# A change to a kernel

A Trainium2 kernel in raw Bass. Each change is traced through the code before it is run; then its result is given, and at the end why.

## The inputs

From the reference program:

~~~python
D_MODEL = 1024
BATCH = 1
SEQ = 512
DEPTH = 2
MEM_LEN = 256
D_FF = 2816
CONV_CH = 256
CONV_W = 31
SC_CH = 256
SC_W = 3
N_HEADS = 8
HEAD_DIM = 64
ATT_W = N_HEADS * HEAD_DIM
IDX_HEADS = 4
IDX_DIM = 64
TOPK_MAX = 256
Q_BLOCK = 128
ROPE_THETA = 10000.0
XA_HEADS = 4
XA_DIM = D_MODEL // XA_HEADS
MIX_W = CONV_CH + SC_CH + ATT_W
SPLIT_SIZES = (CONV_CH, CONV_CH,
               SC_CH, SC_CH, SC_CH,
               ATT_W, ATT_W, ATT_W,
               IDX_HEADS * IDX_DIM, IDX_DIM, IDX_HEADS)
N_IN = sum(SPLIT_SIZES)
SPLIT_POINTS = tuple(int(v) for v in np.cumsum(SPLIT_SIZES)[:-1])
IDX_SCALE = (IDX_HEADS ** -0.5) * (IDX_DIM ** -0.5)
EPS = 1e-6
MLA_HEADS = 4
MLA_NOPE = 128
MLA_ROPE = 64
MLA_V = 128
MLA_Q_RANK = 384
MLA_KV_RANK = 256
MLA_ROPE_BASE = 10000.0
GLA_HEADS = 4
GLA_DK = 32
GLA_DV = 64
GLA_GATE_RANK = 16
GLA_GATE_NORM = 16.0
GLA_CHUNK = 64
RET_HEADS = 4
RET_DK = 32
RET_DV = 64
RET_CHUNK = 64
RET_ROPE_BASE = 10000.0
D_IN = sum(IN_SIZES)
def setup_inputs(seed=0):
    out = dict(first_inputs(seed))
    for name, value in second_inputs(seed + 1).items():
        if name != "x":
            out[name + "_2"] = value
    return out
def setup_inputs(seed=0):
    import zlib
    import numpy as np
    out = dict(_drawn_inputs(seed))
    spreads = {}
    factors = {'ffn1_norm': 3.982,
     'conf_ln_g': 4.667,
     'conf_ln_b': 3.669,
     'xa_norm': 8.0,
     'mem_norm': 8.0,
     'ffn2_norm': 3.561,
     'final_norm': 3.674,
     'mla_q_norm_2': 6.896,
     'mla_out_norm_2': 9.217,
     'gla_b_gate_2': 8.0,
     'gla_out_norm_2': 21.883,
     'ret_out_norm_2': 33.301,
     'ffn_norm_2': 3.228,
     'ffn_conv_b_2': 4.66,
     'final_norm_2': 21.581}
    for name, (base, spread) in spreads.items():
        noise = np.random.default_rng([zlib.crc32(name.encode()), seed]).standard_normal(out[name].shape)
        drawn = base * np.exp(spread * noise) if base else spread * noise
        out[name] = __import__('jax').numpy.asarray(drawn.astype(out[name].dtype))
    for name, factor in factors.items():
        out[name] = (out[name] * factor).astype(out[name].dtype)
    return out
~~~

## The kernel

This version passes the check below. Parts that the changes do not touch are left out, as marked.

~~~python
import numpy as np
import concourse.bass as bass
from concourse import mybir
F32 = mybir.dt.float32
F32R = mybir.dt.float32r
I32 = mybir.dt.int32
U8 = mybir.dt.uint8
ACT = mybir.ActivationFunctionType
ALU = mybir.AluOpType
AXX = mybir.AxisListType.X
P = 128
S = 512
T = S // P
D = 1024
KD = D // P
L = 2
F = 2816
KF = F // P
M = 256
# ... lines 20 to 26 left out
CONVW = 31
# ... lines 28 to 31 left out
NPAR1 = 5 * KD + 2 * CONVW + 3 * 2 + 2 * 3 + KD
NPAR2 = KD + 3 + 2 + 4 + 1 + 2 + 2 + KD + KD
# ... lines 34 to 43 left out
LEAD = 2
FIRST_BLOCK = (0, 4, 7, 9)
# ... lines 46 to 53 left out
        self.sem, self.per_layer, self.lead = sem, per_layer, lead
# ... lines 55 to 59 left out
        self.half = layer * (per_layer // 2) + i + (stack_start + c) // 2
        self.slot = c % 2
def program(nc, x_in, mem_in, pos_in, par1, par2, convpar, consts, masks, gate_w,
            gu1, dn1, widx, mid, gu2, dn2, mix2, up2, dn3, y_out):
    leads = []
    def sig(name, per_layer, lead=0):
        s = Signal(nc.alloc_semaphore(name), per_layer, lead)
        if lead:
            leads.append((s.sem, lead))
        return s
# ... lines 70 to 72 left out
    def place(name, shape, dt=F32, at=None):
        where = top[0] if at is None else at
        t = nc.alloc_sbuf_tensor_at(name, [P] + list(shape), dt, offset=where)
        if at is None:
            top[0] += (int(np.prod(shape)) * (1 if dt == U8 else 4) + 31) // 32 * 32
            assert top[0] <= nc.sbuf_usable_end, (name, top[0], nc.sbuf_usable_end)
        return t
    x = place("x", [KD, S])
    hh_at = top[0]
    hh = place("h_hi", [KD, S], F32R)
    yf_at = top[0]
    hl = place("h_lo", [KD, S], F32R)
# ... lines 85 to 90 left out
    halfcol = place("halfcol", [2])
# ... lines 92 to 99 stand in the diff
    hf = place("scaled", [2, S])
# ... lines 101 to 103 left out
    dg = place("diagonals", [2, 8, P])
# ... lines 105 to 111 stand in the diff
    al = place("act_lo", [KF, S], F32R)
# ... lines 113 to 116 left out
    memn = place("mem_normed", [KD, M])
    sg, af, cv = sq, hf, dg[:, :, :, :].rearrange("p b e c -> p b (e c)")
    gs, rstd_rows = cv[:, :, S:2 * S], ssum
# ... lines 120 to 133 left out
    bias = place("bias", [1280])
# ... lines 135 to 142 left out
    cgate = place("c_gate", [2, S])
    xpad = place("conv_in", [2, CONVW - 1 + S])
    acc = place("conv_acc", [2, S])
# ... lines 146 to 155 left out
    mf = place("mem_scaled", [2, M])
# ... lines 157 to 163 left out
    qx_hi = place("qx_hi", [KD, S], F32R, at=region)
    qx_lo = place("qx_lo", [KD, S], F32R, at=top[0])
# ... lines 166 to 183 left out
    branch_at = top[0]
# ... lines 185 to 203 left out
    cq = place("c_q", [3, S], at=pair_at)
    ckv = place("c_kv", [2, S], at=pair_at + 3 * S * 4)
    lmask = place("lmask", [LEVELS, P], U8)
    zb = place("zb", [2, S])
    cum = place("cum", [S])
    k3 = place("k3", [3, P])
# ... lines 210 to 215 stand in the diff
    qr_hi = place("qr_hi", [2, S], F32R)
# ... lines 217 to 224 left out
    banks = nc.alloc_psum_tensor("banks", [P, 8, S], F32)
    bank = [banks[:, i, :] for i in range(8)]
    class Ring:
        raw_in = [nc.alloc_semaphore("ring_raw_in0"), nc.alloc_semaphore("ring_raw_in1")]
        hi = nc.alloc_semaphore("ring_hi")
        split = nc.alloc_semaphore("ring_split")
        done = nc.alloc_semaphore("ring_done")
    leads += [(Ring.split, LEAD), (Ring.done, LEAD)]
    consts_in = nc.alloc_semaphore("consts_in")
    x_in_sem = nc.alloc_semaphore("x_in_sem")
    setup = nc.alloc_semaphore("setup_done")
    led = nc.alloc_semaphore("lead_given")
# ... lines 237 to 244 stand in the diff
        sum = sig("norm_summed", 0, LEAD)
# ... lines 246 to 250 left out
        hi = sig("norm_hi", 0, LEAD)
        lo = sig("norm_lo", 0, LEAD)
# ... lines 253 to 268 left out
    ffn1norm, mixnorm, xanorm, ffn2norm = [
        Norm(KD, 1 + i, KD * (1 + i), KD * i, KD + KD * scaled, 4, N1, W1) for i, scaled in enumerate((0, 0, 1, 2))]
    finalnorm = Norm(KD, 1 + 4 * L, KD + N1 * L, 0, KD + W1 * L)
    attnorm, cqnorm, cknorm, ffn3norm = [
        Norm(k, 2 + 4 * L + i, 2 * KD + N1 * L + before, N1 * L + before, 2 * KD + W1 * L + before, 4, N2, W2)
        for i, (k, before) in enumerate([(KD, 0), (3, KD), (2, KD + 3), (KD, KD + 5)])]
    endnorm = Norm(KD, 2 + 8 * L, 2 * KD + (N1 + N2) * L, 0, 2 * KD + (W1 + W2) * L)
# ... lines 276 to 279 left out
        conv = sig("ffn_conv", 0)
# ... lines 281 to 322 left out
    ffn1, ffn2, ffn3 = Ffn("ffn1", ffn1norm, 0, 2), Ffn("ffn2", ffn2norm, 1, 2), Ffn("ffn3", ffn3norm, 2 * L, 1)
# ... lines 324 to 339 left out
    ln_y, ya = sig("ln_y", 2), sig("ya", 2)
    scin, scconv, yb_s = sig("sc_in", 2), sig("sc_conv", 10), sig("yb", 2)
    yab_hi, yab_lo = sig("yab_hi", 4), sig("yab_lo", 4)
    out1_x = sig("out1_x", KD, LEAD)
    mscaled, mhi, mlo = sig("mem_scaled", KD), sig("mem_hi", KD, LEAD), sig("mem_lo", KD, LEAD)
    kv_hi, kv_lo = sig("kv_hi", 12), sig("kv_lo", 12, LEAD)
    qx_hi_s, qx_lo_s = sig("qx_hi", KD), sig("qx_lo", KD, LEAD)
    wo_x = sig("wo_x", KD, LEAD)
# ... lines 348 to 353 left out
    gk_dve, gk_act = sig("gk_dve", 4), sig("gk_act", 2)
# ... lines 355 to 365 left out
    hs_dg, hs_bc = sig("hs_dg", KD), sig("hs_bc", KD, LEAD)
# ... lines 367 to 374 stand in the diff
    QN0, KN0, MO0, GB0, GO0, RO0, FN0 = KD, KD + 3, KD + 5, KD + 9, KD + 10, KD + 12, KD + 14
    FIN2 = FN0 + KD
    def f32(ap):
        return ap.bitcast(F32)
# ... lines 379 to 406 left out
        def at(c, i=0):
# ... lines 408 to 437 left out
        def at(c, i=0):
# ... lines 439 to 452 left out
    def norm_act_squares(act, n, l, src, ready, width=S, first=0, end=None):
        for k in range(first, n.k if end is None else end):
            ready(act, k)
            act.wait_ge(n.sum.sem, n.sum(l, max(k - 1, 0)))
            act.activation(sq[:, k % 2, 0:width], src(k), ACT.Square).then_inc(n.sq.sem, 1)
# ... lines 458 to 466 left out
    def norm_dve_sum_tile(v, n, l, k, width=S):
        v.wait_ge(n.sq.sem, n.sq(l, k + 1))
        if k == 0:
            v.tensor_scalar(ssum[:, 0:width], sq[:, 0, 0:width], 1.0, None, ALU.mult).then_inc(n.sum.sem, 1)
        else:
            v.wait_ge(n.sum.sem, n.sum(l, k))
            v.tensor_tensor(ssum[:, 0:width], ssum[:, 0:width], sq[:, k % 2, 0:width], ALU.add)\
                .then_inc(n.sum.sem, 1)
# ... lines 475 to 487 stand in the diff
            .then_inc(n.inv.sem, 1)
        v.wait_ge(n.inv.sem, n.inv(l, 1))
        v.reciprocal(st[:, 1, 0:n.tiles], st[:, 0, 0:n.tiles]).then_inc(n.inv.sem, 1)
    def refine_root(v, root, square, tmp, sem, done):
        v.tensor_tensor(tmp, root, root, ALU.mult).then_inc(sem, 1)
        v.wait_ge(sem, done + 1)
        v.scalar_tensor_tensor(tmp, tmp, -0.5, square, ALU.mult, ALU.mult).then_inc(sem, 1)
        v.wait_ge(sem, done + 2)
        v.scalar_tensor_tensor(root, tmp, 1.5, root, ALU.add, ALU.mult).then_inc(sem, 1)
        v.wait_ge(sem, done + 3)
    def norm_dve_diagonals(v, n, l):
        v.wait_ge(n.rstd.sem, n.rstd(l, 1))
        refine_root(v, st[:, 2, 0:n.tiles], st[:, 0, 0:n.tiles], st[:, 1, 0:n.tiles], n.inv.sem, n.inv(l, 2))
        for t in range(n.tiles):
            last = v.tensor_scalar(dg[:, 0, t, :], ident[:, :], st[:, 2, t:t + 1], None, ALU.mult)
        last.then_inc(n.dg.sem, 1)
    def norm_dve_scale(v, n, l, src, gain, hi_dst, lo_dst, plain_dst=None, width=S, between=None):
        v.wait_ge(n.spread.sem, n.spread(l, 2))
        def lo(k):
            v.wait_ge(n.hi.sem, n.hi(l, k + 1))
            v.tensor_tensor(lo_dst(k), hf[:, k % 2, 0:width], f32(hi_dst(k)), ALU.subtract).then_inc(n.lo.sem, 1)
        for k in range(n.k):
            if plain_dst is None:
                v.wait_ge(n.lo.sem, n.lo(l, max(k - 1, 0)))
            out = hf[:, k % 2, 0:width] if plain_dst is None else plain_dst(k)
            if gain is None:
                v.tensor_tensor(out, src(k), bank[7][:, 0:width], ALU.mult).then_inc(n.scaled.sem, 1)
            else:
                v.scalar_tensor_tensor(out, src(k), gain(k), bank[7][:, 0:width], ALU.mult, ALU.mult)\
                    .then_inc(n.scaled.sem, 1)
            if plain_dst is None and k >= 1:
                lo(k - 1)
            if between is not None:
                between(k)
        if plain_dst is None:
            lo(n.k - 1)
# ... lines 524 to 528 left out
    def norm_pe_spread(pe, n, l):
        pe.wait_ge(n.dg.sem, n.dg(l, 1))
        for t in range(n.tiles):
            mm = pe.matmul(bank[7][:, t * P:(t + 1) * P], ones[:, :], dg[:, 0, t, :], start=True, stop=True)
        mm.then_inc(n.spread.sem, 1)
    def norm_act(act, n, l, src, ready, hi_dst=None, width=S):
# ... lines 535 to 538 left out
    def norm_dve(v, n, l, src, gain, hi_dst=None, lo_dst=None, plain_dst=None, width=S):
        norm_dve_inverse(v, n, l)
        norm_dve_diagonals(v, n, l)
        norm_dve_scale(v, n, l, src, gain, hi_dst, lo_dst, plain_dst, width)
# ... lines 543 to 545 left out
    def x_tile(k):
        return x[:, k, :]
    def hh_tile(k):
        return hh[:, k, :]
    def hl_tile(k):
        return hl[:, k, :]
    def column_tile(pe, ch, out, k_tiles, m_hi, m_lo, first=0, ready=None):
        for k in range(k_tiles):
            if ready is not None:
                ready(k)
            b = (first + k) * P
            mm = mm3(pe, out, wh[:, ch.slot, b:b + P], wl[:, ch.slot, b:b + P], m_hi(k), m_lo(k),
                     k == 0, k == k_tiles - 1)
        return mm
    def landed(pe, ch):
        pe.wait_ge(Ring.split, ch.n + 1 + LEAD)
    def products_done(eng, ch):
        eng.wait_ge(Ring.done, ch.n + 1 + LEAD)
    def ffn_pe(pe, f, l, at):
        def project(part, i, s, first=0):
            ps, freed = ((0, f.gate), (2, f.act))[part]
            ch = at(part, i * 2 + (s + first))
            landed(pe, ch)
# ... lines 569 to 580 stand in the diff
                    project(part, i, s, first=2)
        with pe.Fori(0, KD // 2) as i:
            for s in range(2):
                pe.wait_ge(f.x.sem, f.x(l, i * 2 + (s - 1)))
                for half in range(2):
                    ch = at(2 * KF + half, i * 2 + s)
                    landed(pe, ch)
                    pe.wait_ge(f.act_lo.sem, f.act_lo(l, KH * (half + 1)))
                    for k in range(KH):
                        mm = mm3(pe, bank[4 + s][:, :], wh[:, ch.slot, k * P:(k + 1) * P],
                                 wl[:, ch.slot, k * P:(k + 1) * P], ah[:, KH * half + k, :], al[:, KH * half + k, :],
# ... lines 592 to 602 stand in the diff
                tile = i * 2 + s
# ... lines 604 to 611 stand in the diff
                    act.wait_ge(f.act.sem, f.act(l, i * 2 + (s - 1)))
# ... lines 613 to 624 stand in the diff
        v.tensor_scalar(rstd_rows[:, :], bank[7][:, :], 1.0, None, ALU.mult).then_inc(f.rstd.sem, 1)
        v.wait_ge(f.rstd.sem, f.rstd(l, 1))
        gate(v, 7)
        with v.Fori(0, KF // 2) as i:
            for s in range(2):
                tile = i * 2 + s
                products_done(v, at(0, tile))
                v.tensor_tensor(gs[:, s, :], bank[s][:, :], rstd_rows[:, :], ALU.mult).then_inc(f.gate.sem, 1)
                if conv:
# ... lines 634 to 640 stand in the diff
                products_done(v, at(1, tile))
                v.wait_ge(f.gated.sem, f.gated(l, tile + 1))
                v.wait_ge(f.act_hi.sem, f.act_hi(l, i * 2 + (s - 1)))
                v.tensor_tensor(af[:, s, :], sg[:, s, :], bank[2 + s][:, :], ALU.mult).then_inc(f.act.sem, 1)
                v.wait_ge(f.act_hi.sem, f.act_hi(l, tile + 1))
                v.tensor_tensor(al[:, bass.ds(tile, 1), :], af[:, s, :], f32(ah[:, bass.ds(tile, 1), :]),
                                ALU.subtract).then_inc(f.act_lo.sem, 1)
        def add(d):
# ... lines 649 to 655 stand in the diff
            if s < a.items:
# ... lines 657 to 737 left out
    CONV_TILE, IDX_TILE, SHORT_TILE = 0, 4, 15
# ... lines 739 to 749 left out
        half, mt = (i - 8) // 2, (i - 8) % 2
# ... lines 751 to 755 left out
    def mix1_pe(pe, l):
        norm_pe(pe, mixnorm, l)
        def tile(j, ready=None):
# ... lines 759 to 765 left out
        ch = at1(l)(64)
# ... lines 767 to 832 left out
        for d in range(KD):
# ... lines 834 to 836 left out
            column_tile(pe, ch, bank[d % 2][:, :], KD, hh_tile, hl_tile).then_inc(Ring.done, 1)
    def short_conv(g, l):
        g.wait_ge(evicted.sem, evicted(l, 21))
        g.wait_ge(mixnorm.lo.sem, mixnorm.lo(l, KD))
        for k in range(2):
            g.tensor_tensor(cgate[:, k, :], cgate[:, k, :], bh[:, k, :], ALU.mult).then_inc(scin.sem, 1)
# ... lines 843 to 849 stand in the diff
            first = 4 * lag - 2
            g.wait_ge(scconv.sem, scconv(l, first))
            for k in range(2):
                tap(hf[:, k, :], k, lag)
            for k in range(2):
                g.wait_ge(scconv.sem, scconv(l, first + k + 1))
                g.tensor_tensor(yb[:, k, lag:S], yb[:, k, lag:S], hf[:, k, 0:S - lag], ALU.add)\
                    .then_inc(scconv.sem, 1)
# ... lines 858 to 860 left out
    def xat_pe(pe, l):
# ... lines 862 to 874 left out
        for half in range(2):
# ... lines 876 to 887 left out
        for d in range(KD):
# ... lines 889 to 891 left out
            column_tile(pe, ch, bank[d % 2][:, :], KD, hh_tile, hl_tile,
                        ready=lambda k: pe.wait_ge(xanorm.lo.sem, xanorm.lo(l, k + 1))).then_inc(Ring.done, 1)
# ... lines 894 to 910 left out
        for d in range(KD):
# ... lines 912 to 918 stand in the diff
            products_done(act, mid_chunk(l, tile_chunk(j)))
            rotary = j - IDX_TILE if IDX_TILE <= j < SHORT_TILE else None
            if j < IDX_TILE:
                dst = (aval, asig)[j % 2][:, j // 2, :]
            elif rotary is None:
                dst = (cgate, bh, bgate)[(j - SHORT_TILE) // 2][:, (j - SHORT_TILE) % 2, :]
            elif rotary < 3:
                dst = ix_raw[:, rotary, :]
            else:
                dst = qk_raw[:, rotary - 3, :]
# ... lines 929 to 952 left out
        for k in range(2):
            act.wait_ge(ln_dev.sem, ln_dev(l, k + 1))
            act.activation(sq[:, k, :], acc[:, k, :], ACT.Square).then_inc(ln_sq.sem, 1)
        act.wait_ge(ln_inv.sem, ln_inv(l, 1))
# ... lines 957 to 967 stand in the diff
        act.wait_ge(ya.sem, ya(l, 2))
        for k in range(2):
            act.activation(hh[:, k, :], acc[:, k, :], ACT.Copy).then_inc(yab_hi.sem, 1)
        for k in range(2):
            act.wait_ge(yb_s.sem, yb_s(l, k + 1))
            act.activation(hh[:, 2 + k, :], yb[:, k, :], ACT.Copy).then_inc(yab_hi.sem, 1)
# ... lines 974 to 978 left out
    def xat_act(act, l):
# ... lines 980 to 982 left out
        def ready(a, k):
            if k == KD - 1:
                takes_over(a, mem_w_chunk(l, 1))
                split_hi(a, mem_w_chunk(l, 1))
            a.wait_ge(out1_x.sem, out1_x(l, k + 1))
        norm_act_squares(act, xanorm, l, x_tile, ready)
        def kv(i):
            if i < 8:
                split_hi(act, mem_w_chunk(l, i + 2))
            hi, _, n = kv_parts(i)
# ... lines 993 to 999 left out
        norm_act_hi(act, xanorm, l, hh_tile,
# ... lines 1001 to 1003 left out
        for d in range(KD):
            products_done(act, mid_chunk(l, XQ_CHUNK + d))
# ... lines 1006 to 1012 stand in the diff
        v.tensor_tensor(tmp[:, 0, :], raw_tile, cos, ALU.mult).then_inc(sem, 1)
        ready()
        v.tensor_tensor(tmp[:, 1, :], swapped, sin, ALU.mult).then_inc(sem, 1)
        v.wait_ge(sem, n + 2)
        v.tensor_tensor(tmp[:, 2, :], tmp[:, 0, :], tmp[:, 1, :], ALU.add).then_inc(sem, 1)
        v.wait_ge(sem, n + 3)
        v.tensor_scalar(hi, tmp[:, 2, :], 1.0, None, ALU.mult).then_inc(sem, 1)
# ... lines 1020 to 1026 stand in the diff
            lo = ix_lo[:, j, :] if j < 3 else qk_lo[:, j - 3, :]
# ... lines 1028 to 1030 left out
            rotate(v, raw_tile, swapped, cos1[:, :], sin1[:, :], rt, hi, lo, rope1.sem,
                   rope1(l, 5 * j), lambda: v.wait_ge(swap1[j].sem, swap1[j](l, 64))).then_inc(rope1.sem, 1)
        v.memset(xpad[:, :, 0:CONVW - 1], 0.0).then_inc(glu.sem, 1)
        for k in range(2):
            first = k * (CONVW + 1)
            v.wait_ge(evicted.sem, evicted(l, 2 * k + 2))
# ... lines 1037 to 1046 stand in the diff
                else:
                    v.wait_ge(conv1.sem, conv1(l, first + j - 1))
                    v.scalar_tensor_tensor(part, xpad[:, k, j:j + S], w, part, ALU.mult, ALU.add).then_inc(conv1.sem, 1)
            v.wait_ge(conv1.sem, conv1(l, first + CONVW))
            v.tensor_tensor(acc[:, k, :], acc[:, k, :], rt[:, k, :], ALU.add).then_inc(conv1.sem, 1)
# ... lines 1052 to 1113 left out
        def out_lo(h):
            r = head_rows(h)
            v.wait_ge(dsa.y_hi.sem, dsa.y_hi(l, h + 1))
            v.tensor_tensor(hl[r, 4 + h // 2, :], bank[4 + h % 2][r, :], f32(hh[r, 4 + h // 2, :]), ALU.subtract)\
                .then_inc(dsa.y_lo.sem, 1)
        attention_dve(v, dsa, l, 64 ** -0.5, SCORE_BANKS, dsa_bias, causal_tiles, pt_hi, pt_lo, out_lo)
    def xat_dve(v, l):
        def mem_lo(k):
            v.wait_ge(mhi.sem, mhi(l, k + 1))
# ... lines 1123 to 1129 stand in the diff
        def add_mix(d):
            products_done(v, mid_chunk(l, OUT_CHUNK + d))
            v.tensor_tensor(x[:, d, :], x[:, d, :], bank[d % 2][:, :], ALU.add).then_inc(out1_x.sem, 1)
            if d == KD - 1:
                split_lo(v, mem_w_chunk(l, 1))
        add_tiles(v, add_mix, xanorm, l)
        def kv(i):
            if i < 8:
                split_lo(v, mem_w_chunk(l, i + 2))
            hi, lo, n = kv_parts(i)
            v.wait_ge(kv_hi.sem, kv_hi(l, i + 1))
            v.tensor_tensor(lo, kv_bank(i)[:, 0:n], f32(hi), ALU.subtract).then_inc(kv_lo.sem, 1)
        for i in range(4):
            kv(i)
        norm_dve_inverse(v, xanorm, l)
# ... lines 1145 to 1151 stand in the diff
        for d in range(KD):
            v.wait_ge(qx_hi_s.sem, qx_hi_s(l, d + 1))
            v.tensor_tensor(qx_lo[:, d, :], bank[d % 2][:, :], f32(qx_hi[:, d, :]), ALU.subtract)\
                .then_inc(qx_lo_s.sem, 1)
# ... lines 1156 to 1168 stand in the diff
        return j if j < 11 else j + 4
# ... lines 1170 to 1189 left out
    def mix2_pe(pe, l):
        norm_pe(pe, attnorm, l)
        def tile(j):
# ... lines 1193 to 1195 left out
            column_tile(pe, ch, bank[j % 2][:, :], KD, hh_tile, hl_tile,
                        ready=lambda k: pe.wait_ge(attnorm.lo.sem, attnorm.lo(l, k + 1))).then_inc(Ring.done, 1)
# ... lines 1198 to 1275 left out
        ch = mix2_chunk(l, U_CHUNK + 3)
# ... lines 1277 to 1281 left out
        ch = mix2_chunk(l, U_CHUNK + 4)
# ... lines 1283 to 1328 left out
        for d in range(KD):
# ... lines 1330 to 1336 stand in the diff
        def evict(j):
            products_done(act, mix2_chunk(l, z_chunk(j)))
            dst = (glr[:, :], gqk[:, 0, :], gqk[:, 1, :], rqk[:, 0, :], rqk[:, 1, :], kr_raw[:, :], cq[:, 0, :],
                   cq[:, 1, :], cq[:, 2, :], ckv[:, 0, :], ckv[:, 1, :], gates[:, 0, :], gates[:, 1, :],
                   gates[:, 2, :], gates[:, 3, :])[j]
            act.activation(dst, bank[j % 2][:, :], ACT.Silu if j >= 11 else ACT.Copy).then_inc(z_ev.sem, 1)
# ... lines 1343 to 1396 left out
        for i in range(14):
            products_done(act, u_chunk(l, i))
            dst = qr_raw[:, i - 4, :] if i in (4, 5) else u_parts(i)[0]
# ... lines 1400 to 1409 left out
        for k in range(KD):
            act.wait_ge(hs_tot.sem, hs_tot(l, k - 1))
            act.activation(sq[:, k % 2, :], yf[:, k, :], ACT.Square).then_inc(hs_sq.sem, 1)
        act.wait_ge(hs_inv.sem, hs_inv(l, 1))
        act.activation(st[:, 2, :], st[:, 1, :], ACT.Sqrt).then_inc(hs_rstd.sem, 1)
        for k in range(KD):
            if k < 4:
# ... lines 1417 to 1428 stand in the diff
        v.wait_ge(rswap_s.sem, rswap_s(l, 16 * 8))
# ... lines 1430 to 1442 left out
        v.scalar_tensor_tensor(zb[:, 0, :], zb[:, 0, :], 0.0, zb[:, 1, :], ALU.min, ALU.subtract)\
            .then_inc(gk_dve.sem, 1)
        v.wait_ge(gk_dve.sem, gk_dve(l, 3))
        v.tensor_tensor_scan(cum[:, :], scanmask[:, :], zb[:, 0, :], 0.0, ALU.mult, ALU.add).then_inc(gk_dve.sem, 1)
        norm_dve_sum(v, cqnorm, l)
# ... lines 1448 to 1458 stand in the diff
            v.tensor_tensor(pair[:, b, :, :], score_banks(b), decay[:, c - a, :, :], ALU.mult)\
                .then_inc(ret_at.sem, 1)
        def level(lv):
            if lv < 7:
                size = P >> lv
                blocks = cum[:, :].rearrange("p (n b) -> p n b", b=size)
                middle = blocks[:, :, size // 2 - 1:size // 2].to_broadcast([P, S // size, size])
                v.wait_ge(gk_dve.sem, gk_dve(l, 4))
# ... lines 1467 to 1485 left out
        for a in range(T):
            last = v.memset(pair[:, FIRST_BLOCK[a], :, :], 0.0)
# ... lines 1488 to 1516 left out
        for i in range(14):
            hi, lo = u_parts(i)
# ... lines 1519 to 1535 left out
        def diagonals(k):
            v.wait_ge(hs_bc.sem, hs_bc(l, k - 1))
            for e in range(4 if k < 4 else 8):
                c = 4 * k + e if k < 4 else 16 + 8 * (k - 4) + e
                last = v.tensor_scalar(dg[:, k % 2, e, :], ident[:, :], st[:, 2, c:c + 1], None, ALU.mult)
            last.then_inc(hs_dg.sem, 1)
        def out_gain(k):
            return MO0 + k if k < 4 else GO0 + k - 4
        diagonals(0)
# ... lines 1545 to 1551 stand in the diff
                .then_inc(hs_n.sem, 1)
            v.wait_ge(hs_n.sem, hs_n(l, k + 1))
            if k >= 4:
# ... lines 1555 to 1565 stand in the diff
        return lambda c, i=0: Chunk(0, C1, l, 61 + MIX1_CHUNKS + c, i)
    def ffn3_at(l):
        return lambda c, i=0: Chunk(L * C1, C2, l, MIX2_CHUNKS + c, i)
    CONST_LOADS = 7
    with nc.Block() as block:
        @block.sync
        def _(sp):
            sp.dma_start(rt[:, 1, :].bitcast(I32), pos_in.partition_broadcast(P)).then_inc(consts_in, 16)
            for dst, c0, c1 in ((ident[:, :], *CONST["ident"]), (causal[:, :], *CONST["causal"]),
                                (halfcol[:, :], *CONST["halfcol"]), (cols[:, :], *CONST["cols"])):
                sp.dma_start(dst, consts[:, c0:c1]).then_inc(consts_in, 16)
            for e in range(2):
                c0 = CONST["halves"][0] + e * P
                sp.dma_start(halves[:, e, :], consts[:, c0:c0 + P]).then_inc(consts_in, 16)
            sp.dma_start(memn[:, :, :], mem_in).then_inc(x_in_sem, 16)
# ... lines 1581 to 1594 stand in the diff
                sp.dma_start(decay[:, :, :, :].rearrange("p d h q -> p (d h q)"),
                             consts[:, CONST["decay"][0]:CONST["decay"][1]]).then_inc(tables2_in.sem, 16)
                sp.dma_start(lmask[:, :, :].rearrange("p v q -> p (v q)").bitcast(I32), masks).then_inc(tables2_in.sem, 16)
                sp.dma_start(gw[0:16, :], gate_w[l, :, :]).then_inc(tables2_in.sem, 16)
                stack2_chunks(sp, l, load)
            for k in range(KD):
                sp.wait_ge(endnorm.scaled.sem, endnorm.scaled(0, k + 1))
                sp.dma_start(y_out[:, k, :], x[:, k, :]).then_inc(y_stored, 16)
            sp.wait_ge(y_stored, 16 * KD)
        @block.gpsimd
        def _(g):
# ... lines 1606 to 1612 left out
            for l in range(L):
                stack2_chunks(g, l, split)
        @block.scalar
        def _(act):
            act.wait_ge(led, len(leads))
            for e in range(2):
                act.wait_ge(tab, 17)
# ... lines 1620 to 1641 stand in the diff
            v.memset(ones[:, :], 1.0).then_inc(setup, 1)
# ... lines 1643 to 1654 left out
            for part in TWO_PI_PARTS:
                step(v.scalar_tensor_tensor(ang, turns, -part, ang, ALU.mult, ALU.add))
# ... lines 1657 to 1660 left out
            step(v.tensor_scalar(ang, ang, PI / 2, None, ALU.add))
            step(v.tensor_tensor(ang, ang, over, ALU.add))
            step(v.tensor_scalar(ang, ang, PI, -PI, ALU.min, ALU.max))
# ... lines 1664 to 1690 stand in the diff
            pe.wait_ge(setup, 2)
            pe.wait_ge(consts_in, 16 * CONST_LOADS)
            norm_pe(pe, memnorm, 0)
            for l in range(L):
                ffn_pe(pe, ffn1, l, ffn1_at(l))
                mix1_pe(pe, l)
                xat_pe(pe, l)
                ffn_pe(pe, ffn2, l, ffn2_at(l))
            norm_pe(pe, finalnorm, 0)
            for l in range(L):
                mix2_pe(pe, l)
                ffn_pe(pe, ffn3, l, ffn3_at(l))
            norm_pe(pe, endnorm, 0)
CONST = {}
_at = 0
# ... lines 1706 to 1762 left out
    mid, widx, par1 = [], [], []
# ... lines 1764 to 1775 left out
    mix2, par2, convpar = [], [], []
# ... lines 1777 to 1818 left out
~~~

## The check

Each version is built for the chip and then run in the instruction-level simulator with its race detector on. The run must end, and the outputs must be finite and agree with the reference within bounds. A version can fail by a data race, a semaphore race, a deadlock, NaN or inf, wrong values, a read of memory that it has not written, or a refusal by the build. The simulator fills memory that was never written with NaN and refuses most reads of bytes that still belong to an earlier tile.

## Change 1, to the kernel above

~~~diff
--- before.py
+++ after.py
@@ -92,8 +92,8 @@
     ident = place("ident", [P])
     causal = place("causal", [S])
     cols = place("cols", [4])
-    p1 = place("params1", [NPAR1])
-    p2 = place("params2", [NPAR2])
+    p1 = place("params1", [L, NPAR1])
+    p2 = place("params2", [L, NPAR2])
     st = place("stats", [3, 48])
     sq_at = top[0]
     sq = place("squares", [2, S])
@@ -105,7 +105,7 @@
     one = place("one", [4])
     gate_cells = place("gate_cells", [8])
     small = place("small", [4, 4])
-    cpar = place("conv_par", [KF, 4])
+    cpar = place("conv_par", [L, KF, 4])
     rt = dg[:, :, :, :].rearrange("p b e c -> p (b e c)")[:, 0:3 * S].rearrange("p (n s) -> p n s", n=3)
     region = top[0]
     ah = place("act_hi", [KF, S], F32R)
@@ -210,6 +210,8 @@
     etot = place("etot", [T])
     scanmask = place("scanmask", [S])
     top[0] = branch_at
+    mix_hi = place("mix_hi", [KD, S], F32R, at=branch_at)
+    mix_lo = place("mix_lo", [KD, S], F32R, at=branch_at + KD * S * 4)
     qn_hi = place("qn_hi", [MH, S], F32R)
     qn_lo = place("qn_lo", [MH, S], F32R)
     qr_hi_at = top[0]
@@ -237,8 +239,7 @@
     tab = nc.alloc_semaphore("rope_table_steps")
     tab_sin = nc.alloc_semaphore("rope_sines")
     y_stored = nc.alloc_semaphore("y_stored")
-    par1_in, par2_in = sig("par1_in", 16), sig("par2_in", 16)
-    cpar_in = sig("cpar_in", 16)
+    params_in, params2_in = nc.alloc_semaphore("params_in"), nc.alloc_semaphore("params2_in")
     tables2_in = sig("tables2_in", 16 * 8)
     class NormSems:
         sq = sig("norm_squared", 0)
@@ -367,8 +368,8 @@
     hs_n, hs_g = sig("hs_n", KD, LEAD), sig("hs_g", 4)
     hs_hi, hs_lo = sig("hs_hi", KD, LEAD), sig("hs_lo", KD)
     out2_x = sig("out2_x", KD, LEAD)
-    def par1_at(group, k):
-        return p1[:, group * KD + k:group * KD + k + 1]
+    def par1_at(l, group, k):
+        return p1[:, l, group * KD + k:group * KD + k + 1]
     CW0 = 5 * KD
     CB0, LG0, LB0, SC0 = CW0 + 2 * CONVW, CW0 + 2 * CONVW + 2, CW0 + 2 * CONVW + 4, CW0 + 2 * CONVW + 6
     FIN1 = SC0 + 6
@@ -475,13 +476,17 @@
     def norm_dve_sum(v, n, l, width=S):
         for k in range(n.k):
             norm_dve_sum_tile(v, n, l, k, width)
-    def add_tiles(v, add, n, l, last=True):
+    def add_tiles(v, add, n, l, low=None):
         for d in range(KD):
             add(d)
-            if d >= 1:
+            if low is not None and d >= 1:
+                low(d - 1)
+            if 1 <= d < KD - 1 or d == KD - 1 and low is None:
                 norm_dve_sum_tile(v, n, l, d - 1)
-        if last:
-            norm_dve_sum_tile(v, n, l, KD - 1)
+        if low is not None:
+            low(KD - 1)
+            norm_dve_sum_tile(v, n, l, KD - 2)
+        norm_dve_sum_tile(v, n, l, KD - 1)
     def norm_dve_inverse(v, n, l):
         v.wait_ge(n.spread.sem, n.spread(l, 1))
         v.tensor_scalar(st[:, 0, 0:n.tiles], bank[6][:, 0:n.tiles], 1.0 / (n.k * P), 1e-6, ALU.mult, ALU.add)\
@@ -569,12 +574,12 @@
             pe.wait_ge(freed.sem, freed(l, i * 2 + (s + first - 1)))
             column_tile(pe, ch, bank[ps + s][:, :], KD, hh_tile, hl_tile,
                         ready=lambda k: pe.wait_ge(f.norm.lo.sem, f.norm.lo(l, k + 1))).then_inc(Ring.done, 1)
-        project(0, 0, 0)
+        for part in range(2):
+            project(part, 0, 0)
         norm_pe_totals(pe, f.norm, l)
-        project(1, 0, 0)
-        norm_pe_spread(pe, f.norm, l)
         for part in range(2):
             project(part, 0, 1)
+        norm_pe_spread(pe, f.norm, l)
         with pe.Fori(0, KF // 2 - 1) as i:
             for s in range(2):
                 for part in range(2):
@@ -592,11 +597,11 @@
                                  half == 0 and k == 0, half == 1 and k == KH - 1)
                     mm.then_inc(Ring.done, 1)
     def ffn_act(act, f, l, gain, ready, conv):
-        norm_act_squares(act, f.norm, l, x_tile, ready, end=KD - 1)
-        ready(act, KD - 1)
         for k in range(KD):
+            ready(act, k)
             act.activation(hh[:, k, :], x[:, k, :], ACT.Copy, scale=gain(k)).then_inc(f.norm.hi.sem, 1)
-        norm_act_squares(act, f.norm, l, x_tile, ready, first=KD - 1)
+            act.wait_ge(f.norm.sum.sem, f.norm.sum(l, max(k - 1, 0)))
+            act.activation(sq[:, k % 2, :], x[:, k, :], ACT.Square).then_inc(f.norm.sq.sem, 1)
         norm_act_root(act, f.norm, l)
         with act.Fori(0, KF // 2) as i:
             for s in range(2):
@@ -604,8 +609,8 @@
                 act.wait_ge(f.gate.sem, f.gate(l, tile + 1))
                 if conv:
                     act.wait_ge(f.act.sem, f.act(l, i * 2 + (s - 1)))
-                    act.activation(cv[:, s, 0:S], gs[:, s, :], ACT.Identity, bias=cpar[:, bass.ds(tile, 1), 3],
-                                   scale=cpar[:, bass.ds(tile, 1), 2]).then_inc(f.conv.sem, 1)
+                    act.activation(cv[:, s, 0:S], gs[:, s, :], ACT.Identity, bias=cpar[:, l, bass.ds(tile, 1), 3],
+                                   scale=cpar[:, l, bass.ds(tile, 1), 2]).then_inc(f.conv.sem, 1)
                     act.wait_ge(f.conv.sem, f.conv(l, tile * 3 + 3))
                     act.activation(sg[:, s, :], cv[:, s, 0:S], ACT.Silu).then_inc(f.silu.sem, 1)
                 else:
@@ -613,12 +618,11 @@
                     act.activation(sg[:, s, :], gs[:, s, :], ACT.Silu).then_inc(f.silu.sem, 1)
                 act.wait_ge(f.act.sem, f.act(l, tile + 1))
                 act.activation(ah[:, bass.ds(tile, 1), :], af[:, s, :], ACT.Copy).then_inc(f.act_hi.sem, 1)
-    def ffn_dve(v, f, l, at, gain, conv, half, next_norm, next_l, sum_last=True):
-        for k in range(KD):
-            v.wait_ge(f.norm.hi.sem, f.norm.hi(l, k + 1))
-            v.scalar_tensor_tensor(hl[:, k, :], x[:, k, :], gain(k), f32(hh[:, k, :]), ALU.mult, ALU.subtract)\
-                .then_inc(f.norm.lo.sem, 1)
-        norm_dve_sum_tile(v, f.norm, l, KD - 1)
+    def ffn_low(v, f, l, gain, k):
+        v.wait_ge(f.norm.hi.sem, f.norm.hi(l, k + 1))
+        v.scalar_tensor_tensor(hl[:, k, :], x[:, k, :], gain(k), f32(hh[:, k, :]), ALU.mult, ALU.subtract)\
+            .then_inc(f.norm.lo.sem, 1)
+    def ffn_dve(v, f, l, at, conv, half, next_norm, next_l, low):
         norm_dve_inverse(v, f.norm, l)
         norm_dve_diagonals(v, f.norm, l)
         v.wait_ge(f.norm.spread.sem, f.norm.spread(l, 2))
@@ -634,7 +638,7 @@
                     for lag in (1, 2):
                         v.wait_ge(f.conv.sem, f.conv(l, tile * 3 + lag))
                         v.scalar_tensor_tensor(cv[:, s, lag:S], gs[:, s, 0:S - lag],
-                                               cpar[:, bass.ds(tile, 1), 2 - lag], cv[:, s, lag:S],
+                                               cpar[:, l, bass.ds(tile, 1), 2 - lag], cv[:, s, lag:S],
                                                ALU.mult, ALU.add).then_inc(f.conv.sem, 1)
                 v.wait_ge(f.silu.sem, f.silu(l, tile + 1))
                 v.tensor_tensor(sg[:, s, :], sg[:, s, :], rstd_rows[:, :], ALU.mult).then_inc(f.gated.sem, 1)
@@ -649,7 +653,7 @@
             products_done(v, at(2 * KF + 1, d))
             v.scalar_tensor_tensor(x[:, d, :], bank[4 + d % 2][:, :], half, x[:, d, :], ALU.mult, ALU.add)\
                 .then_inc(f.x.sem, 1)
-        add_tiles(v, add, next_norm, next_l, last=sum_last)
+        add_tiles(v, add, next_norm, next_l, low)
     def attention_pe(pe, a, l, emit_score, score_banks, freed, key_tiles, emit_out, emptied):
         NB = len(score_banks)
         for s in range(a.items + AHEAD + LAG + 1):
@@ -843,7 +847,7 @@
         g.wait_ge(scin.sem, scin(l, 2))
         def tap(dst, k, lag):
             c = SC0 + 2 * (2 - lag) + k
-            g.tensor_tensor(dst, cgate[:, k, :], p1[:, c:c + 1].to_broadcast([P, S]), ALU.mult).then_inc(scconv.sem, 1)
+            g.tensor_tensor(dst, cgate[:, k, :], p1[:, l, c:c + 1].to_broadcast([P, S]), ALU.mult).then_inc(scconv.sem, 1)
         for k in range(2):
             tap(yb[:, k, :], k, 0)
         for lag in range(1, 3):
@@ -912,7 +916,8 @@
             ch = mid_chunk(l, XO_CHUNK + d)
             landed(pe, ch)
             pe.wait_ge(wo_x.sem, wo_x(l, d - 1))
-            column_tile(pe, ch, bank[d % 2][:, :], KD, hh_tile, hl_tile).then_inc(Ring.done, 1)
+            column_tile(pe, ch, bank[d % 2][:, :], KD, lambda k: qx_hi[:, k, :], lambda k: qx_lo[:, k, :])\
+                .then_inc(Ring.done, 1)
     def mix1_act(act, l):
         norm_act(act, mixnorm, l, x_tile, lambda a, k: a.wait_ge(ffn1.x.sem, ffn1.x(l, k + 1)), hh_tile)
         def evict(j):
@@ -957,11 +962,10 @@
         act.activation(asig[:, 1, :], asig[:, 0, :], ACT.Ln).then_inc(ln_rstd.sem, 1)
         act.wait_ge(ln_rstd.sem, ln_rstd(l, 1))
         act.activation(aval[:, 0, :], asig[:, 1, :], ACT.Exp, scale=-0.5).then_inc(ln_rstd.sem, 1)
-        act.wait_ge(par1_in.sem, par1_in(l, 16))
         for k in range(2):
             act.wait_ge(ln_y.sem, ln_y(l, k + 1))
-            act.activation(acc[:, k, :], acc[:, k, :], ACT.Silu, bias=p1[:, LB0 + k:LB0 + k + 1],
-                           scale=p1[:, LG0 + k:LG0 + k + 1]).then_inc(ya.sem, 1)
+            act.activation(acc[:, k, :], acc[:, k, :], ACT.Silu, bias=p1[:, l, LB0 + k:LB0 + k + 1],
+                           scale=p1[:, l, LG0 + k:LG0 + k + 1]).then_inc(ya.sem, 1)
         products_done(act, mid_chunk(l, V_CHUNK + 3))
         for t in range(T):
             act.activation(v_hi[:, t, :], bank[4 + t][:, :], ACT.Copy).then_inc(v_hi_s.sem, 1)
@@ -1006,7 +1010,7 @@
             act.activation(qx_hi[:, d, :], bank[d % 2][:, :], ACT.Copy).then_inc(qx_hi_s.sem, 1)
         def out_hi(h):
             for e in range(2):
-                act.activation(hh[:, 2 * h + e, :], bank[4 + 2 * (h % 2) + e][:, :], ACT.Copy)\
+                act.activation(qx_hi[:, 2 * h + e, :], bank[4 + 2 * (h % 2) + e][:, :], ACT.Copy)\
                     .then_inc(xat.y_hi.sem, 1)
         attention_act(act, xat, l, 256 ** -0.5, XSCORE_BANKS, lambda t: MT, xpt_hi, out_hi)
     def rotate(v, raw_tile, swapped, cos, sin, tmp, hi, lo, sem, n, ready):
@@ -1020,7 +1024,7 @@
         v.wait_ge(sem, n + 4)
         return v.tensor_tensor(lo, tmp[:, 2, :], f32(hi), ALU.subtract)
     def mix1_dve(v, l):
-        norm_dve(v, mixnorm, l, x_tile, lambda k: par1_at(1, k), hh_tile, hl_tile)
+        norm_dve(v, mixnorm, l, x_tile, lambda k: par1_at(l, 1, k), hh_tile, hl_tile)
         v.wait_ge(tab_sin, 2)
         def rope(j):
             hi = ix_hi[:, j, :] if j < 3 else qk_hi[:, j - 3, :]
@@ -1037,10 +1041,10 @@
             v.tensor_tensor(xpad[:, k, CONVW - 1:], aval[:, k, :], asig[:, k, :], ALU.mult).then_inc(glu.sem, 1)
             v.wait_ge(glu.sem, glu(l, k + 2))
             for j in range(CONVW):
-                w = p1[:, CW0 + 2 * j + k:CW0 + 2 * j + k + 1]
+                w = p1[:, l, CW0 + 2 * j + k:CW0 + 2 * j + k + 1]
                 part = acc[:, k, :] if j % 2 == 0 else rt[:, k, :]
                 if j == 0:
-                    v.tensor_scalar(part, xpad[:, k, 0:S], w, p1[:, CB0 + k:CB0 + k + 1], ALU.mult, ALU.add)\
+                    v.tensor_scalar(part, xpad[:, k, 0:S], w, p1[:, l, CB0 + k:CB0 + k + 1], ALU.mult, ALU.add)\
                         .then_inc(conv1.sem, 1)
                 elif j == 1:
                     v.tensor_scalar(part, xpad[:, k, 1:1 + S], w, None, ALU.mult).then_inc(conv1.sem, 1)
@@ -1123,7 +1127,7 @@
             v.tensor_tensor(mh_lo[:, k, :], mf[:, k % 2, :], f32(mh_hi[:, k, :]), ALU.subtract).then_inc(mlo.sem, 1)
         for k in range(KD):
             v.wait_ge(mlo.sem, mlo(l, max(k - 1, 0)))
-            v.tensor_scalar(mf[:, k % 2, :], memn[:, k, :], par1_at(3, k), None, ALU.mult).then_inc(mscaled.sem, 1)
+            v.tensor_scalar(mf[:, k % 2, :], memn[:, k, :], par1_at(l, 3, k), None, ALU.mult).then_inc(mscaled.sem, 1)
             if k >= 1:
                 mem_lo(k - 1)
         mem_lo(KD - 1)
@@ -1145,7 +1149,7 @@
         norm_dve_diagonals(v, xanorm, l)
         for i in range(4, 8):
             kv(i)
-        norm_dve_scale(v, xanorm, l, x_tile, lambda k: par1_at(2, k), hh_tile, hl_tile,
+        norm_dve_scale(v, xanorm, l, x_tile, lambda k: par1_at(l, 2, k), hh_tile, hl_tile,
                        between=lambda k: split_lo(v, mem_w_chunk(l, 10 + k)) if k < KD - 1 else None)
         for i in range(8, 12):
             kv(i)
@@ -1156,13 +1160,13 @@
         def out_lo(h):
             for e in range(2):
                 v.wait_ge(xat.y_hi.sem, xat.y_hi(l, 2 * h + e + 1))
-                v.tensor_tensor(hl[:, 2 * h + e, :], bank[4 + 2 * (h % 2) + e][:, :], f32(hh[:, 2 * h + e, :]),
+                v.tensor_tensor(qx_lo[:, 2 * h + e, :], bank[4 + 2 * (h % 2) + e][:, :], f32(qx_hi[:, 2 * h + e, :]),
                                 ALU.subtract).then_inc(xat.y_lo.sem, 1)
         attention_dve(v, xat, l, 256 ** -0.5, XSCORE_BANKS, None, lambda t: MT, xpt_hi, xpt_lo, out_lo)
         def add_cross(d):
             products_done(v, mid_chunk(l, XO_CHUNK + d))
             v.tensor_tensor(x[:, d, :], x[:, d, :], bank[d % 2][:, :], ALU.add).then_inc(wo_x.sem, 1)
-        add_tiles(v, add_cross, ffn2norm, l, last=False)
+        add_tiles(v, add_cross, ffn2norm, l, lambda k: ffn_low(v, ffn2, l, lambda d: par1_at(l, 4, d), k))
     def mix2_chunk(l, m):
         return Chunk(L * C1, C2, l, m)
     def z_chunk(j):
@@ -1330,7 +1334,7 @@
             ch = mix2_chunk(l, OUT2_CHUNK + d)
             landed(pe, ch)
             pe.wait_ge(out2_x.sem, out2_x(l, d - 1))
-            column_tile(pe, ch, bank[d % 2][:, :], KD, hh_tile, hl_tile,
+            column_tile(pe, ch, bank[d % 2][:, :], KD, lambda k: mix_hi[:, k, :], lambda k: mix_lo[:, k, :],
                         ready=lambda k: pe.wait_ge(hs_lo.sem, hs_lo(l, k + 1))).then_inc(Ring.done, 1)
     def mix2_act(act, l):
         norm_act(act, attnorm, l, x_tile, lambda a, k: a.wait_ge(ffn3.x.sem, ffn3.x(l, k + 1 - KD)), hh_tile)
@@ -1417,12 +1421,12 @@
                 act.wait_ge(hs_n.sem, hs_n(l, k + 1))
             else:
                 act.wait_ge(hs_g.sem, hs_g(l, k - 3))
-            act.activation(hh[:, k, :], hf[:, k % 2, :], ACT.Copy).then_inc(hs_hi.sem, 1)
+            act.activation(mix_hi[:, k, :], hf[:, k % 2, :], ACT.Copy).then_inc(hs_hi.sem, 1)
     def mix2_dve(v, l):
-        norm_dve(v, attnorm, l, x_tile, lambda k: p2[:, k:k + 1], hh_tile, hl_tile)
+        norm_dve(v, attnorm, l, x_tile, lambda k: p2[:, l, k:k + 1], hh_tile, hl_tile)
         v.wait_ge(tables2_in.sem, tables2_in(l, 16 * 8))
         v.wait_ge(gk_ps.sem, gk_ps(l, 1))
-        v.tensor_scalar(zb[:, 0, :], bank[7][:, :], p2[:, GB0:GB0 + 1], None, ALU.add).then_inc(gk_dve.sem, 1)
+        v.tensor_scalar(zb[:, 0, :], bank[7][:, :], p2[:, l, GB0:GB0 + 1], None, ALU.add).then_inc(gk_dve.sem, 1)
         v.wait_ge(gk_dve.sem, gk_dve(l, 1))
         v.scalar_tensor_tensor(zb[:, 1, :], zb[:, 0, :], -1.0, zb[:, 0, :], ALU.mult, ALU.min)\
             .then_inc(gk_dve.sem, 1)
@@ -1448,11 +1452,11 @@
         norm_dve_inverse(v, cqnorm, l)
         norm_dve_diagonals(v, cqnorm, l)
         norm_dve_sum(v, cknorm, l)
-        norm_dve_scale(v, cqnorm, l, lambda k: cq[:, k, :], lambda k: p2[:, QN0 + k:QN0 + k + 1],
+        norm_dve_scale(v, cqnorm, l, lambda k: cq[:, k, :], lambda k: p2[:, l, QN0 + k:QN0 + k + 1],
                        lambda k: cq_hi[:, k, :], lambda k: cq_lo[:, k, :])
         norm_dve_inverse(v, cknorm, l)
         norm_dve_diagonals(v, cknorm, l)
-        norm_dve_scale(v, cknorm, l, lambda k: ckv[:, k, :], lambda k: p2[:, KN0 + k:KN0 + k + 1],
+        norm_dve_scale(v, cknorm, l, lambda k: ckv[:, k, :], lambda k: p2[:, l, KN0 + k:KN0 + k + 1],
                        lambda k: ck_hi[:, k, :], lambda k: ck_lo[:, k, :])
         for b, (a, c) in enumerate(BLOCKS):
             v.wait_ge(ret_ps.sem, ret_ps(l, b + 1))
@@ -1545,7 +1549,7 @@
         for k in range(KD):
             if k + 1 < KD:
                 diagonals(k + 1)
-            gain = p2[:, out_gain(k):out_gain(k) + 1]
+            gain = p2[:, l, out_gain(k):out_gain(k) + 1]
             v.wait_ge(hs_bc.sem, hs_bc(l, k + 1))
             v.wait_ge(hs_hi.sem, hs_hi(l, k - 1))
             v.scalar_tensor_tensor(hf[:, k % 2, :], yf[:, k, :], gain, bank[2 + k % 2][:, :], ALU.mult, ALU.mult)\
@@ -1555,11 +1559,12 @@
                 v.tensor_tensor(hf[:, k % 2, :], hf[:, k % 2, :], gates[:, k - 4, :], ALU.mult).then_inc(hs_g.sem, 1)
                 v.wait_ge(hs_g.sem, hs_g(l, k - 3))
             v.wait_ge(hs_hi.sem, hs_hi(l, k + 1))
-            v.tensor_tensor(hl[:, k, :], hf[:, k % 2, :], f32(hh[:, k, :]), ALU.subtract).then_inc(hs_lo.sem, 1)
+            v.tensor_tensor(mix_lo[:, k, :], hf[:, k % 2, :], f32(mix_hi[:, k, :]), ALU.subtract).then_inc(hs_lo.sem, 1)
         def add_mix(d):
             products_done(v, mix2_chunk(l, OUT2_CHUNK + d))
             v.tensor_tensor(x[:, d, :], x[:, d, :], bank[d % 2][:, :], ALU.add).then_inc(out2_x.sem, 1)
-        add_tiles(v, add_mix, ffn3norm, l, last=False)
+        add_tiles(v, add_mix, ffn3norm, l,
+                  lambda k: ffn_low(v, ffn3, l, lambda d: p2[:, l, FN0 + d:FN0 + d + 1], k))
     def ffn1_at(l):
         return lambda c, i=0: Chunk(0, C1, l, c, i)
     def ffn2_at(l):
@@ -1581,14 +1586,16 @@
             sp.dma_start(x[:, :, :], x_in).then_inc(x_in_sem, 16)
             sp.wait_ge(led, len(leads))
             for l in range(L):
-                sp.wait_ge(ffn1.norm.lo.sem, ffn1.norm.lo(l, 0))
-                sp.dma_start(p1[:, :], par1[l, :, :]).then_inc(par1_in.sem, 16)
+                sp.dma_start(p1[:, l, :], par1[l, :, :]).then_inc(params_in, 16)
+            for l in range(L):
                 stack1_chunks(sp, l, load)
+                if l == 0:
+                    for e in range(L):
+                        sp.dma_start(p2[:, e, :], par2[e, :, :]).then_inc(params2_in, 16)
+                        sp.dma_start(cpar[:, e, :, :], convpar[e, :, :, :]).then_inc(params2_in, 16)
             for l in range(L):
                 sp.wait_ge(finalnorm.scaled.sem, finalnorm.scaled(0, KD))
                 sp.wait_ge(ffn3.x.sem, ffn3.x(l, 0))
-                sp.dma_start(p2[:, :], par2[l, :, :]).then_inc(par2_in.sem, 16)
-                sp.dma_start(cpar[:, :, :], convpar[l, :, :, :]).then_inc(cpar_in.sem, 16)
                 for dst, name in ((mcos[:, :], "mcos"), (msin[:, :], "msin"), (rcos[:, :], "rcos"),
                                   (rsin[:, :], "rsin"), (scanmask[:, :], "scanmask")):
                     sp.dma_start(dst, consts[:, CONST[name][0]:CONST[name][1]]).then_inc(tables2_in.sem, 16)
@@ -1620,22 +1627,20 @@
                 act.activation((cos1, sin1)[e][:, :], rt[:, 2, :] if e == 0 else rbuf[:, 0, :], ACT.Sin)\
                     .then_inc(tab_sin, 1)
             act.wait_ge(x_in_sem, 32)
+            act.wait_ge(params_in, 16 * L)
             norm_act(act, memnorm, 0, lambda k: memn[:, k, :], lambda a, k: None, width=M)
             for l in range(L):
-                def after_ffn2(a, k):
-                    a.wait_ge(ffn2.x.sem, ffn2.x(l, k + 1 - KD))
-                    if k == KD - 1:
-                        a.wait_ge(par1_in.sem, par1_in(l, 16))
-                ffn_act(act, ffn1, l, lambda k: par1_at(0, k), after_ffn2, False)
+                ffn_act(act, ffn1, l, lambda k: par1_at(l, 0, k),
+                        lambda a, k: a.wait_ge(ffn2.x.sem, ffn2.x(l, k + 1 - KD)), False)
                 mix1_act(act, l)
                 xat_act(act, l)
-                ffn_act(act, ffn2, l, lambda k: par1_at(4, k), lambda a, k: a.wait_ge(wo_x.sem, wo_x(l, k + 1)), False)
+                ffn_act(act, ffn2, l, lambda k: par1_at(l, 4, k), lambda a, k: a.wait_ge(wo_x.sem, wo_x(l, k + 1)), False)
             norm_act(act, finalnorm, 0, x_tile, lambda a, k: a.wait_ge(ffn2.x.sem, ffn2.x(L - 1, k + 1)))
             act.wait_ge(finalnorm.scaled.sem, finalnorm.scaled(0, KD))
             for l in range(L):
                 mix2_act(act, l)
-                act.wait_ge(cpar_in.sem, cpar_in(l, 16))
-                ffn_act(act, ffn3, l, lambda k: p2[:, FN0 + k:FN0 + k + 1], lambda a, k: a.wait_ge(out2_x.sem, out2_x(l, k + 1)), True)
+                act.wait_ge(params2_in, 32 * L)
+                ffn_act(act, ffn3, l, lambda k: p2[:, l, FN0 + k:FN0 + k + 1], lambda a, k: a.wait_ge(out2_x.sem, out2_x(l, k + 1)), True)
             norm_act(act, endnorm, 0, x_tile, lambda a, k: a.wait_ge(ffn3.x.sem, ffn3.x(L - 1, k + 1)))
         @block.vector
         def _(v):
@@ -1664,27 +1669,30 @@
             while steps[0] < 17:
                 step(v.memset(over[:, 0:1], 0.0))
             v.wait_ge(x_in_sem, 32)
+            v.wait_ge(params_in, 16 * L)
             norm_dve_sum(v, memnorm, 0, M)
             norm_dve(v, memnorm, 0, lambda k: memn[:, k, :], None, plain_dst=lambda k: memn[:, k, :], width=M)
-            for k in range(KD - 1):
+            def ffn1_low(l):
+                return lambda k: ffn_low(v, ffn1, l, lambda d: par1_at(l, 0, d), k)
+            for k in range(KD):
+                ffn1_low(0)(k)
                 norm_dve_sum_tile(v, ffn1norm, 0, k)
             for l in range(L):
-                v.wait_ge(par1_in.sem, par1_in(l, 16))
-                ffn_dve(v, ffn1, l, ffn1_at(l), lambda k: par1_at(0, k), False, 0.5, mixnorm, l)
+                ffn_dve(v, ffn1, l, ffn1_at(l), False, 0.5, mixnorm, l, None)
                 mix1_dve(v, l)
                 xat_dve(v, l)
-                ffn_dve(v, ffn2, l, ffn2_at(l), lambda k: par1_at(4, k), False, 0.5, ffn1norm, l + 1,
-                        sum_last=False)
-            norm_dve_sum_tile(v, finalnorm, 0, KD - 1)
-            norm_dve(v, finalnorm, 0, x_tile, lambda k: p1[:, FIN1 + k:FIN1 + k + 1], plain_dst=x_tile)
+                if l + 1 < L:
+                    ffn_dve(v, ffn2, l, ffn2_at(l), False, 0.5, ffn1norm, l + 1, ffn1_low(l + 1))
+                else:
+                    ffn_dve(v, ffn2, l, ffn2_at(l), False, 0.5, finalnorm, 0, None)
+            norm_dve(v, finalnorm, 0, x_tile, lambda k: p1[:, L - 1, FIN1 + k:FIN1 + k + 1], plain_dst=x_tile)
             v.wait_ge(finalnorm.scaled.sem, finalnorm.scaled(0, KD))
             norm_dve_sum(v, attnorm, 0)
             for l in range(L):
-                v.wait_ge(par2_in.sem, par2_in(l, 16))
-                v.wait_ge(cpar_in.sem, cpar_in(l, 16))
+                v.wait_ge(params2_in, 32 * L)
                 mix2_dve(v, l)
-                ffn_dve(v, ffn3, l, ffn3_at(l), lambda k: p2[:, FN0 + k:FN0 + k + 1], True, 1.0, attnorm, l + 1)
-            norm_dve(v, endnorm, 0, x_tile, lambda k: p2[:, FIN2 + k:FIN2 + k + 1], plain_dst=x_tile)
+                ffn_dve(v, ffn3, l, ffn3_at(l), True, 1.0, attnorm, l + 1, None)
+            norm_dve(v, endnorm, 0, x_tile, lambda k: p2[:, L - 1, FIN2 + k:FIN2 + k + 1], plain_dst=x_tile)
         @block.tensor
         def _(pe):
             pe.wait_ge(led, len(leads))
~~~

### Trace

1. Inventory, in diff order.
 - p1, p2, cpar gain an `[L, ...]` axis.
 - `mix_hi`/`mix_lo` are placed at `branch_at`, 8·512·4 = 16384 bytes per partition each.
 - par1_in, par2_in, cpar_in become `params_in`, `params2_in`.
 - `par1_at` takes l.
 - `add_tiles` takes `low` and interleaves it with the sums.
 - `ffn_pe`: project(0) and project(1) of tile 0 (banks 0, 2), totals (bank 6), projects of tile 1 (banks 1, 3), spread (bank 7).
 - `ffn_act` writes hh(k) and sq(k) per k. `ffn_low` writes hl(k) from the preceding `add_tiles`, or, for ffn1 of layer 0, from the DVE driver's own loop.
 - cpar and tap indices gain l.
 - The cross output projection reads qx_hi/qx_lo; attention outputs land there.
 - The second output projection reads mix_hi/mix_lo.
 - SP loads all parameters once. The ACT and DVE drivers drop the per-layer waits for par1_in; in stack 2 they wait for `params2_in` instead.

2. Parameters. `sp.dma_start(p1[:, l, :], ...).then_inc(params_in, 16)` runs twice, to 32. ACT and DVE wait for `16 * L` = 32, the full total, before memnorm. Stack 2 has two DMAs for each e, four in all, 64 = `32 * L`. DVE waits before `mix2_dve` and ACT before ffn3. GpSimd's `tap` reads p1 without its own wait, but it waits `mixnorm.lo`, which DVE raises after its params wait. Every load has its own bytes, so removing the reload waits leaves no overwrite to order.

3. Does the new `add_tiles` deadlock with `ffn_act`? With low: add 0; add 1, low 0, sum 0; and so on through d = 6, giving sums 0..5. At d = 7: add 7, low 6. Then low 7, sum 6, sum 7. ACT at k = 0 writes hh(0) and then sq(0) once earlier norms are summed. At k = 4, sq(4) waits for 3 sums. At k = 7, hh(7) follows sq(6), which waits for 5 sums; DVE has made 6 when it blocks in low 7. sq(7) then waits for 6 sums, tiles 0..5, so slot 1 (tile 5) is free. Every wait can be met. With `low=None`, sums 0..6 occur in the loop and sum 7 after it, each once.

4. Final norm: the last ffn2 now passes `finalnorm, 0, None`, so all eight sums are made there and the separate sum of tile 7 is removed. The count stays eight.

5. qx reuse. `out_hi(h)` overwrites qx_hi tiles 2h, 2h+1. Those are head h's own query tiles (256 dims), and its output depends on its completed scores. The attention internals are left out, but that data dependence stands. The qx_lo write follows y_hi.

6. mix_hi overlaps qn_hi and whatever follows it. ACT writes it after squaring all of yf, behind `hs_inv`, hence after the branches have produced yf. The full layout at `branch_at` is left out, so nothing more is claimed. Is yf harmed by writing hl early (yf_at is hl's address)? `ffn_low` runs in `add_tiles`, after the whole DVE loop over yf, and each hs_hi that loop awaited follows ACT's squares. That stays ordered.

7. ffn2 into ffn1: the down projection uses banks 4 and 5, while project uses 0..3. Early hl/hh writes follow the products of the down projection, which PE finishes after its projects. No conflict there.

8. Cross output into ffn2. PE first runs eight columns: `pe.wait_ge(wo_x.sem, wo_x(l, d - 1))`, then `column_tile(pe, ch, bank[d % 2][:, :], ...)`. Column 6 goes to bank 0 and column 7 to bank 1. Before column 7 PE has waited for wo_x count 6, so adds 0..5 are finished. Add 6, `v.tensor_tensor(x[:, d, :], x[:, d, :], bank[d % 2][:, :], ALU.add)`, reads bank 0 and is not covered.

9. The next PE work is `project(0, 0, 0)` of ffn2, writing `bank[ps + s]` = bank 0. Which waits precede its first matmul?
 - `landed`: the weight split. Split chunk reuse is tied to Ring.done, which PE raises. The stack-1 split code is left out; the printed lines give no DVE add as its source.
 - `freed.sem, freed(l, -1)`: f.gate from before this layer's ffn2, which says nothing of add 6.
 - `ready(0)`: `f.norm.lo(l, 1)`.

10. What does lo(l, 1) now imply? low(0) runs on DVE right after add 1. It needs hi(1), and ACT's hh(0) needs only wo_x(l, 1). So it can be met with adds 2..7 outstanding. Before the change, ACT wrote hh(0) only after `ready(act, KD - 1)`, i.e. wo_x count 8, so lo(1) covered all adds. That cover is gone.

11. Question: do later k close it? lo(l, 6), for tile 5, is issued after add 6, but PE reaches that at k = 5; the k = 0 matmuls with start already write bank 0. Thus PE's write and DVE's read of add 6 in bank 0, the same partitions, are unordered. The Trainium skill's PSUM page says TensorE writing while VectorE reads the same bank × quadrant collides and is not arbitrated, and that software must guard it by semaphore.

12. Bank 1: project(0, 0, 1) follows project(1, 0, 0), whose predecessor needed lo(8), after add 7. That one is ordered.

13. ffn3 repeats the fault: column 7 waits out2_x count 6 plus hs_lo, and then ffn3's project(0, 0, 0) waits only lo(l, 1) from the early low(0).

14. PE's move of `norm_pe_spread` behind tile 1's projects: those wait f.gate(l, 0) and f.act(l, 0), both earlier work, and lo. No cycle with DVE's inverse, which needs only totals.

15. Weighing: no build refusal or deadlock appears in the printed lines. The missing order on bank 0 exists whatever the timing, and a race detector should report it at the first cross-output-to-ffn2 handover in layer 0. Forecast: a data race. What could overturn it is an order hidden in the left-out split code.

Verdict before the run: it fails with a data race (chance of passing: 10 in 100).

### Result

The version failed with a data race.

~~~text
PsumBankConflict: PSUM bank conflict (core 0): PE WRITE(banks) and the earlier DVE READ(banks) both use PSUM bank 0, partitions 0-31, and nothing orders them: the earlier instruction is DVE instruction #929 and engine PE is only synchronized with DVE instructions through #926.
Prior Instruction I-5807 : DVE TensorTensor wait:S[ring_done]>=127 out=[dt.float32@x_49_set+3072:[[4096, 128], [1, 512]]] in=[dt.float32@x_49_set+3072:[[4096, 128], [1, 512]], dt.float32@banks_set:[[4096, 128], [1, 512]]] op=AluOpType.add  update:S[wo_x]++1
Current Instruction I-12330 :  PE Matmult wait:S[norm_lo]>=27 out=[dt.float32@banks_set:[[4096, 128], [1, 512]]] in=[dt.float32r@h_hi_50_set:[[4096, 128], [1, 512]], dt.float32r@w_hi_54_set:[[2816, 128], [1, 128]]] start_tensor_calc=True stop_tensor_calc=False tile_size=(128, 128) tile_position=(0, 0) 
~~~

## Trying a fix

Step 10 found it: S[norm_lo]>=27 is ffn2's lo(0, 1), 2 + 24 + 1, while DVE #929 is add 6 (x offset 3072 = 6 · 512) reading bank 0. A repair that leaves both on bank 0 must order add 6 before project(0, 0, 0), and likewise at step 13's ffn3 handover.

~~~diff
--- before.py
+++ after.py
@@ -919,4 +919,5 @@
             column_tile(pe, ch, bank[d % 2][:, :], KD, lambda k: qx_hi[:, k, :], lambda k: qx_lo[:, k, :])\
                 .then_inc(Ring.done, 1)
+        pe.wait_ge(wo_x.sem, wo_x(l, KD - 1))
     def mix1_act(act, l):
         norm_act(act, mixnorm, l, x_tile, lambda a, k: a.wait_ge(ffn1.x.sem, ffn1.x(l, k + 1)), hh_tile)
@@ -1337,4 +1338,5 @@
             column_tile(pe, ch, bank[d % 2][:, :], KD, lambda k: mix_hi[:, k, :], lambda k: mix_lo[:, k, :],
                         ready=lambda k: pe.wait_ge(hs_lo.sem, hs_lo(l, k + 1))).then_inc(Ring.done, 1)
+        pe.wait_ge(out2_x.sem, out2_x(l, KD - 1))
     def mix2_act(act, l):
         norm_act(act, attnorm, l, x_tile, lambda a, k: a.wait_ge(ffn3.x.sem, ffn3.x(l, k + 1 - KD)), hh_tile)
~~~

After the last column PE waits for count 7, so add 6 has read bank 0; lo count 8 in the first projection covers add 7 and bank 1. Add 6 needs only column 6 and earlier low and sum work, so no cycle arises, and no count changes. The remaining risk is a second fault that the first hid, chiefly mix_hi and mix_lo over the left-out layout at branch_at. Passing is the likelier outcome. Chance of passing: 77 in 100.

The patched version passed the check.

The pass confirms that the two waits together leave no unordered pair that the check reports; it was not run on a chip. The patch cures the fault and adds no more order than bank 0 needs. It gives up the overlap of the first projection's early matmuls with add 6. The waits could also stand in the PE driver before `ffn_pe`. No run tested the ffn3 wait alone.

## Why change 1 failed

The Trainium skill's PSUM page gives the deciding rule: TensorE's write and VectorE's read of one bank and quadrant need a semaphore between them, and the chip does not arbitrate. Before the change, ACT's `ready(act, KD - 1)` held back every hi and lo write until all adds were done. On a chip, overlapping accesses could raise a PSUM collision error and give wrong data; not run.

The trace in hindsight. Steps 8 to 11 decided it, and they hold: column 7 covers adds 0..5, lo(l, 1) arrives early, and add 6 on bank 0 stays open, at the layer-0 handover forecast in step 15.

Step 9 rested on left-out split code for the absence of another order; the message settles that doubt. Steps 5 and 6 rested partly on left-out attention and layout lines; the patched version keeps those placements and raises no complaint in the simulator.

Step 13's second fault, the out2_x handover to ffn3, was not reached by the failing run. The patched version guards it, but no run shows that fault by itself.

To carry over. When a producer's signal is moved earlier for overlap, list what its wait used to imply: here the first lo had covered every read of the PSUM banks that the next phase rewrites, and once it came early the last reader of bank 0 needed its own wait, while bank 1's stayed covered by lo(8).
